# A change to a kernel

A Trainium2 kernel in raw Bass. Each change is traced through the code before it is run; then its result is given, and at the end why.

## The inputs

From the reference program:

~~~python
D_MODEL = 1024
BATCH = 1
SEQ = 128
DEPTH = 1
DEC_BATCH = 1
DEC_SEQ = 1024
PAST_LEN = 128
GRID_W = 64
CONV_WIDTH = 1024
HGRN_HEADS = 8
HGRN_DK = 128
HGRN_DV = 128
HGRN_KW = HGRN_HEADS * HGRN_DK
HGRN_VW = HGRN_HEADS * HGRN_DV
CHUNK = 32
N_EXPERTS = 16
EC_CAPACITY_FACTOR = 2
D_EXPERT = 1024
EPS = 1e-6
PROJ_WIDTHS = (CONV_WIDTH, CONV_WIDTH, CONV_WIDTH, HGRN_KW, HGRN_KW, HGRN_KW,
               HGRN_VW, HGRN_VW, D_MODEL, D_MODEL)
PROJ_TOTAL = sum(PROJ_WIDTHS)
kernel_name = "hybrid_diffusion_conv_hgrn2_ec_moe_step"
_drawn_inputs = setup_inputs
def setup_inputs(seed: int = 0) -> dict:
    key = jax.random.key(seed)
    ks = jax.random.split(key, 24)
    n = jax.random.normal
    D = D_MODEL
    return {
        'x_prompt': n(ks[0], (BATCH, SEQ, D), jnp.float32),
        'x_sample': n(ks[1], (DEC_BATCH, DEC_SEQ, D), jnp.float32),
        'state_hgrn': 0.5 * n(ks[2], (DEC_BATCH, DEPTH, 2, HGRN_HEADS, HGRN_DK, HGRN_DV), jnp.float32),
        'c': n(ks[3], (DEC_BATCH, D), jnp.float32),
        'c_ctx': n(ks[4], (D,), jnp.float32),
        'w_ada': 0.5 * D ** -0.5 * n(ks[5], (DEPTH, D, 6 * D), jnp.float32),
        'b_ada': 0.02 * n(ks[6], (DEPTH, 6 * D), jnp.float32),
        'norm1': 1.0 + 0.05 * n(ks[7], (DEPTH, D), jnp.float32),
        'w_in': D ** -0.5 * n(ks[8], (DEPTH, D, PROJ_TOTAL), jnp.float32),
        'conv_w': 0.5 * n(ks[9], (DEPTH, 3, CONV_WIDTH), jnp.float32),
        'conv_b': 0.02 * n(ks[10], (DEPTH, CONV_WIDTH), jnp.float32),
        'hgrn_lb': 0.1 * n(ks[11], (2, DEPTH + 1, HGRN_KW), jnp.float32),
        'hgrn_onorm': 1.0 + 0.05 * n(ks[12], (DEPTH, HGRN_VW), jnp.float32),
        'w_out_a': CONV_WIDTH ** -0.5 * n(ks[13], (DEPTH, CONV_WIDTH, D), jnp.float32),
        'w_out_b': HGRN_VW ** -0.5 * n(ks[14], (DEPTH, HGRN_VW, D), jnp.float32),
        'w_o': D ** -0.5 * n(ks[15], (DEPTH, D, D), jnp.float32),
        'norm2': 1.0 + 0.05 * n(ks[16], (DEPTH, D), jnp.float32),
        'w_router': D ** -0.5 * n(ks[17], (DEPTH, D, N_EXPERTS), jnp.float32),
        'w_e_gate': D ** -0.5 * n(ks[18], (DEPTH, N_EXPERTS, D, D_EXPERT), jnp.float32),
        'w_e_up': D ** -0.5 * n(ks[19], (DEPTH, N_EXPERTS, D, D_EXPERT), jnp.float32),
        'w_e_down': D_EXPERT ** -0.5 * n(ks[20], (DEPTH, N_EXPERTS, D_EXPERT, D), jnp.float32),
        'final_norm': 1.0 + 0.05 * n(ks[21], (D,), jnp.float32),
    }
def setup_inputs(seed=0):
    import zlib
    import numpy as np
    out = dict(_drawn_inputs(seed))
    spreads = {}
    factors = {'state_hgrn': 8.0, 'conv_b': 8.0, 'hgrn_onorm': 8.0, 'norm2': 5.164}
    for name, (base, spread) in spreads.items():
        noise = np.random.default_rng([zlib.crc32(name.encode()), seed]).standard_normal(out[name].shape)
        drawn = base * np.exp(spread * noise) if base else spread * noise
        out[name] = __import__('jax').numpy.asarray(drawn.astype(out[name].dtype))
    for name, factor in factors.items():
        out[name] = (out[name] * factor).astype(out[name].dtype)
    return out
~~~

## The kernel

This version passes the check below. Parts that the changes do not touch are left out, as marked.

~~~python
from contextlib import ExitStack
import numpy as np
import concourse.bass as bass
from concourse import mybir
from concourse.alu_op_type import AluOpType as ALU
ACT = mybir.ActivationFunctionType
AX = mybir.AxisListType
F32 = mybir.dt.float32
F32R = mybir.dt.float32r
U32 = mybir.dt.uint32
BF16 = mybir.dt.bfloat16
ds = bass.ds
P = 128
D = 1024
KT = D // P
TL = 8
TN = TL + 1
CTX = TL
T = TN * P
NCH = 3
CH = T // NCH
# ... lines 22 to 26 left out
CAP_C = 2 * P // NE
EPS = 1e-6
PARTS = [(0, 0), (1, 0), (0, 1)]
W_SPLIT = 10 * NH
C_ID = 0
# ... lines 32 to 58 left out
def trunk(nc, x_prompt, x_sample, state, cond, c_ctx, w_ada, b_ada, norm1, w_in, conv_w, conv_b,
# ... lines 60 to 62 left out
    with ctx:
# ... lines 64 to 82 left out
        PS = [ctx.enter_context(nc.psum_tensor(f"bank{i}", [P, 512], F32)) for i in range(8)]
# ... lines 84 to 86 left out
        CST = keep("CST", [P, C_END])
        IDENT = CST[:, C_ID:C_ID + P]
# ... lines 89 to 127 left out
        LBS = pro("LBS", [16, P])
        XT = pro("XT", [P, 2, D])
        XJ = pro("XJ", [P, D])
        XN = pro("XN", [P, 2, D])
# ... lines 132 to 137 stand in the diff
        rows_in = sem("rows_in")
        lbi_in = sem("lbi_in")
        ada_in = [sem(f"ada_in{i}") for i in range(4)]
        x_in_s = [sem(f"x_in{i}") for i in range(2)]
# ... lines 142 to 153 left out
        sq_done = sem("sq_done")
        rs_ln = sem("rs_ln")
        rs_done = sem("rs_done")
        xn_done = sem("xn_done")
        xt_t = sem("xt_t")
        xt_dve = sem("xt_dve")
        xt_act = sem("xt_act")
# ... lines 161 to 164 left out
        w_in_v = w_in[0].rearrange("(k p) n -> p k n", p=P)
        XI, BG, CG, Q, ZF, ZB, IV, OG, GA, GB = (i * D for i in range(10))
        def wload(eng, slot, src, col):
            eng.dma_start(W_FULL[:, slot, 1], src[:, :, ds(col, P)]).then_inc(weights_in[slot], 16)
        def normal_rows(t, half):
            return PS[4 + half + 2 * (t % 2)][:].rearrange("p (k n) -> p k n", k=4), \
                HT_FULL[:, 1, 4 * half:4 * half + 4, t * P:(t + 1) * P]
# ... lines 172 to 177 left out
        def opening_sync(sp):
# ... lines 179 to 184 left out
            sp.dma_start(AW[:, 0], w_ada_v[:, :, 0:512]).then_inc(ada_in[0], 16)
            sp.wait_ge(rows_zero, 2)
            for j in range(4):
                sp.dma_start(BIX[32 * j:32 * j + 2],
                             b_ada[0, 0:2 * D].rearrange("(b j i) -> j b i", j=4, i=P)[j].partition_broadcast(2)) \
                  .then_inc(rows_in, 16)
                sp.dma_start(NIX[32 * j:32 * j + 2],
                             norm1[0].rearrange("(b j i) -> j b i", j=4, i=P)[j].partition_broadcast(2)) \
# ... lines 193 to 202 stand in the diff
            act.dma_start(CWR[0:3, :], conv_w[0]).then_inc(const_in, 16)
            act.dma_start(CWR[3:4, :], conv_b).then_inc(const_in, 16)
            act.dma_start(CWR[4:5, :], onorm).then_inc(const_in, 16)
            act.wait_ge(cond_in, 32)
            nc.scalar.activation(CE[:], CR[:], ACT.Exp, scale=-1.0).then_inc(cond_act, 1)
            act.wait_ge(cond_act, 1)
            nc.scalar.activation(CE[:], CE[:], ACT.Ln, bias=1.0).then_inc(cond_act, 1)
            act.wait_ge(cond_act, 2)
# ... lines 211 to 233 stand in the diff
            high(0)
            act.wait_ge(mod_ct, 1)
# ... lines 236 to 241 stand in the diff
                        ins = nc.scalar.activation(h, h, ACT.Identity, bias=SH1T[:, k, c:c + 1],
                                                   scale=A1T[:, k, c:c + 1])
                ins.then_inc(full_act, 1)
                act.wait_ge(full_dve, n + 1)
                nc.scalar.activation(HT[:, 0, 0:4, cols], HT_FULL[:, 1, 0:4, cols], ACT.Copy).then_inc(h_hi, 1)
                act.wait_ge(full_act, n + 1)
# ... lines 248 to 253 stand in the diff
                for k in range(KT):
                    for j in range(4):
                        ins = nc.tensor.matmul(PS[1][32 * j:32 * j + 2, b * P:(b + 1) * P], CT[:, k, :],
# ... lines 257 to 271 stand in the diff
                ins = nc.tensor.transpose(PS[0][:, 2 * k:2 * k + 2], CR[:, k * P:(k + 1) * P],
                                          IDENT[0:2, 0:2])
            for k in range(KT):
                ins = nc.tensor.transpose(PS[0][:, 16 + 5 * k:21 + 5 * k], CWR[:, k * P:(k + 1) * P],
                                          IDENT[0:5, 0:5])
            ins.then_inc(cond_t, 1)
            pe.wait_ge(lb_step, 7)
            for j in range(2):
                ins = nc.tensor.transpose(PS[2][:, 16 * j:16 * j + 16], LBO[:, j, :], IDENT[0:16, 0:16])
            ins.then_inc(lb_t, 1)
# ... lines 282 to 291 stand in the diff
                ins = nc.tensor.transpose(PS[3][:, b * P:(b + 1) * P], MODX[:, b, :], IDENT)
            ins.then_inc(mod_t, 1)
        def opening_vector(dve):
            nc.vector.memset(PS[1][:], 0.0).then_inc(rows_zero, 1)
# ... lines 296 to 304 left out
            nc.vector.tensor_tensor(CR[:], CR[:], CE[:], ALU.mult).then_inc(cond_silu, 1)
# ... lines 306 to 310 left out
            nc.vector.tensor_tensor(LBO[:, 0, :], LBI[:, 0, :], LBM[:], ALU.mult).then_inc(lb_step, 1)
            dve.wait_ge(lb_step, 6)
            nc.vector.tensor_scalar(LBO[:, 1, :], LBO[:, 0, :], -1.0, 1.0, ALU.mult, ALU.add) \
# ... lines 314 to 317 left out
            dve.wait_ge(lb_t, 1)
            for j in range(2):
                nc.vector.tensor_copy(CW[:, :, 5 + 2 * j:7 + 2 * j],
# ... lines 321 to 337 stand in the diff
                                    BIX[:].rearrange("p b i -> p (b i)"), ALU.add).then_inc(mod_fix, 1)
            dve.wait_ge(mod_fix, 1)
            nc.vector.scalar_tensor_tensor(MODX[:, 2:4], MODX[:, 2:4], 1.0, NIX[:],
                                           ALU.add, ALU.mult).then_inc(mod_fix, 1)
            dve.wait_ge(mod_t, 1)
            for dst, lo_ in ((SH1T, 0), (A1T, 256)):
                ins = nc.vector.tensor_copy(dst[:], PS[3][:, lo_:lo_ + 256].rearrange("p (k r) -> p k r", r=32)[:, :, 0:2])
            ins.then_inc(mod_ct, 1)
            def low(slot):
                dve.wait_ge(w_hi, slot + 1)
                nc.vector.tensor_tensor(W[:, slot, 1], W_FULL[:, slot, 1],
                                        W[:, slot, 0].bitcast(F32), ALU.subtract).then_inc(w_lo, 1)
# ... lines 350 to 355 stand in the diff
                        ins = nc.vector.tensor_scalar(h, h, A1T[:, k, c:c + 1], SH1T[:, k, c:c + 1],
                                                      ALU.mult, ALU.add)
                ins.then_inc(full_dve, 1)
                if n == 0:
                    low(0)
                for half in range(2):
                    ks = slice(4 * half, 4 * half + 4)
                    dve.wait_ge(h_hi, 2 * n + half + 1)
                    nc.vector.tensor_tensor(HT[:, 1, ks, cols], HT_FULL[:, 1, ks, cols],
# ... lines 365 to 370 stand in the diff
        def opening_gpsimd(pool):
            for t in range(2):
                pool.dma_start(XT[:, t], x_rows[t]).then_inc(x_in_s[t], 16)
            for t in range(2, TN):
                pool.wait_ge(xn_done, t - 1)
                pool.dma_start(XT[:, t % 2], x_rows[t]).then_inc(x_in_s[t % 2], 16)
# ... lines 377 to 400 left out
        CWP = br("CWP", [P, NCOL])
        DEC = br("DEC", [P, 2, TN])
        SSQ = br("SSQ", [P, 1])
        RST = br("RST", [P, 1])
# ... lines 405 to 411 stand in the diff
        NS = len(STEPS)
        assert NS % 2 == 0
        P1 = list(range(TL - 1)) + [CTX]
# ... lines 415 to 418 left out
        assert len(FILL) == TN and sum(FILL) == NS - len(F_STEPS)
        def fills():
            j = len(F_STEPS)
# ... lines 422 to 435 left out
        scanned = sem("scanned")
# ... lines 437 to 493 left out
        def expert_rows(eng, q):
            kind, e, kp = ORDER_W[q]
            src = w_e_v["dgu".index(kind)][:, e, 2 * kp:2 * kp + 2, :]
            eng.dma_start(WF[:, q % 8], src).then_inc(we_in[q % 8], 16)
# ... lines 498 to 506 left out
        SPLITS = [3, 4, 0, 1, 2, 3, 4, 0, 1, 2]
# ... lines 508 to 536 left out
        with nc.Block() as block:
            @block.sync
            def _(sp):
                opening_sync(sp)
                def head(g, last):
# ... lines 542 to 551 left out
                    def after(j):
# ... lines 553 to 562 left out
                        if n == NCH - 1 and kind in "xcbgh":
                            slot = "xcbgh".index(kind)
# ... lines 565 to 599 left out
            def _(pe):
                def product_step(g, j):
# ... lines 602 to 612 left out
                    slot = {"f": 0, "w": 1, "v": 2, "q": 3, "o": 4, "x": 0, "c": 1, "b": 2, "g": 3, "h": 4}[kind]
# ... lines 614 to 621 left out
                def values_t(g, n):
# ... lines 623 to 625 left out
                    for i in range(3):
                        ins = nc.tensor.transpose(PS[2 + n % 2][:, i * P:(i + 1) * P],
                                                  VT[:, n % 2, i * P:(i + 1) * P], IDENT)
                    ins.then_inc(v_t, 1)
                def keys_t(g, k):
# ... lines 631 to 635 left out
                    for d in range(2):
                        for i in range(2):
                            ins = nc.tensor.transpose(PS[3 - k % 2][:, (2 * d + i) * P:(2 * d + i + 1) * P],
                                                      KH[:, k % 2, d, i, :], IDENT)
# ... lines 640 to 685 left out
                def outputs_t(g, t):
                    pe.wait_ge(o_norm, g * TN + t + 1)
                    if t >= 2:
                        pe.wait_ge(ob_made, g * TN + t)
                    nc.tensor.transpose(PS[4 + t % 2][:, 0:P], ON[:, t % 2, :], IDENT).then_inc(o_t, 1)
                opening_tensor(pe)
                pe.sem_inc(o_t, 1)
# ... lines 693 to 698 stand in the diff
                    product_step(g, 9)
                    values_t(g, 2)
                    keys_t(g, 0)
                    product_step(g, 10)
# ... lines 703 to 717 left out
                    for t, js in enumerate(fills()):
# ... lines 719 to 733 left out
            def _(act):
                def high(g, i):
                    slot = SPLITS[i]
                    act.wait_ge(weights_in[slot], g * 32 + 16 * loads_of(slot, i))
                    nc.scalar.activation(W[:, slot, 0], W_FULL[:, slot, 1], ACT.Copy).then_inc(w_hi, 1)
                def sigmoid_z(g, i):
# ... lines 740 to 744 left out
                    nc.scalar.activation(b, PS[i % 2][:, 0:CH], ACT.Exp, scale=-1.0).then_inc(z_read, 1)
                    act.wait_ge(z_read, g * 6 + i + 1)
                    nc.scalar.activation(b, b, ACT.Ln, bias=1.0).then_inc(z_ln, 1)
                    if i:
                        log_f(g, i - 1)
# ... lines 750 to 756 stand in the diff
                    nc.scalar.activation(X[:, d, 3 * n:3 * n + 3, 1:XW],
                                         ZS[:, i % 2].rearrange("p (t w) -> p t w", w=P), ACT.Ln,
                                         bias=CWP[:, 5 + d:6 + d], scale=CWP[:, 7 + d:8 + d]).then_inc(lf_made, 1)
                def values(g, n):
                    act.wait_ge(v_t, g * 3 + n + 1)
                    nc.scalar.activation(V[:, 3 * n:3 * n + 3].rearrange("p t n -> p (t n)"),
                                         PS[2 + n % 2][:, 0:CH], ACT.Copy).then_inc(v_made, 1)
                def keys_exp(g, k):
                    if k == 0:
                        act.wait_ge(scanned, g * 6 + 6)
                        nc.scalar.activation(DEC[:].unsqueeze(3), X[:, :, :, P:XW], ACT.Exp)
# ... lines 768 to 771 left out
                    nc.scalar.activation(KH[:, k % 2, 0], KH[:, k % 2, 0], ACT.Exp)
                    nc.scalar.activation(KH[:, k % 2, 1], X[:, 1, group_tiles(k, 1), 0:P], ACT.Exp).then_inc(kh_exp, 1)
                def keys(g, k):
# ... lines 775 to 777 left out
                    nc.scalar.activation(KHT[:, k % 2].rearrange("p i n -> p (i n)"), PS[3 - k % 2][:],
                                         ACT.Copy).then_inc(kht_made, 1)
                def level_exp(g, m, d):
# ... lines 781 to 784 left out
                    nc.scalar.activation(e[:, BACK], e[:, NEAR], ACT.Exp, scale=-1.0).then_inc(e_back, 1)
                    act.wait_ge(e_back, i + 1)
                    nc.scalar.activation(e[:, NEAR:BACK], e[:, NEAR:BACK], ACT.Exp).then_inc(e_exp, 1)
                def edge_exp(g, m):
# ... lines 789 to 791 left out
                    nc.scalar.activation(G[:, m % 2, 0, EDGE, cols].rearrange("p (t w) -> p t w", w=P),
                                         X[:, 0, t0:t0 + n, 1:XW], ACT.Exp)
                    nc.scalar.activation(G[:, m % 2, 1, EDGE, cols], G[:, m % 2, 1, EDGE, cols],
                                         ACT.Exp).then_inc(edge_e, 1)
                def sigmoid_qo(g, j):
# ... lines 797 to 803 left out
                    nc.scalar.activation(b, PS[j % 2][:, 0:CH], ACT.Exp, scale=-1.0).then_inc(qo_exp, 1)
                    act.wait_ge(qo_exp, g * 6 + i + 1)
                    nc.scalar.activation(b, b, ACT.Ln, bias=1.0).then_inc(qo_ln, 1)
                    act.wait_ge(qo_ln, g * 6 + i + 1)
                    nc.scalar.activation(b, b, ACT.Exp, scale=-1.0).then_inc(qo_sig, 1)
                def sigmoid_gate(g, j):
# ... lines 810 to 816 left out
                    nc.scalar.activation(b, PS[j % 2][:, 0:CH], ACT.Exp, scale=-1.0).then_inc(gate_read, 1)
                    act.wait_ge(gate_read, g * 6 + i + 7)
                    nc.scalar.activation(b, b, ACT.Ln, bias=1.0).then_inc(gate_ln, 1)
                    act.wait_ge(gate_ln, g * 6 + i + 1)
                    nc.scalar.activation(b, b, ACT.Exp, scale=-1.0).then_inc(gate_sig, 1)
                def conv_act(g, j):
                    kind, i = STEPS[j]
                    if kind == "x":
# ... lines 825 to 827 left out
                        nc.scalar.activation(CU[:, i % 2], PS[j % 2][:, 0:CH], ACT.Copy).then_inc(x_read, 1)
                    elif kind == "c":
# ... lines 830 to 832 left out
                        nc.scalar.activation(CC[:, i % 2], CU[:, i % 2], ACT.Identity, bias=CWP[:, 3:4],
                                             scale=CWP[:, 1:2]).then_inc(tap1, 1)
                def o_rstd(g, t):
# ... lines 836 to 838 left out
                    nc.scalar.activation(SQJ[:], PS[2 + t % 2][:, 0:P], ACT.Square, accum_out=SSQ[:]).then_inc(o_sq, 1)
                    act.wait_ge(o_sq, g * TN + t + 1)
                    nc.scalar.activation(SSQ[:], SSQ[:], ACT.Ln, bias=EPS, scale=1.0 / P).then_inc(o_ln, 1)
# ... lines 842 to 844 left out
                    nc.scalar.activation(RST[:], SSQ[:], ACT.Exp, scale=-0.5).then_inc(o_rs, 1)
# ... lines 846 to 852 left out
                with act.Fori(0, NH) as g:
# ... lines 854 to 884 left out
                    for t, js in enumerate(fills()):
# ... lines 886 to 901 left out
            def _(dve):
                def low(g, i):
                    slot = SPLITS[i]
                    dve.wait_ge(w_hi, g * 10 + i + 4)
# ... lines 906 to 917 stand in the diff
                def value_read(g, n):
                    dve.wait_ge(product, g * NS + 6 + n + 1)
                    if n >= 2:
                        dve.wait_ge(v_t, g * 3 + n - 1)
                    nc.vector.tensor_copy(VT[:, n % 2], PS[n % 2][:, 0:CH]).then_inc(v_read, 1)
                def key_hat(g, k):
                    dve.wait_ge(kh_exp, g * 4 + k + 1)
                    for d in range(2):
                        kk = KK[:, d].rearrange("p (t n) -> p t n", n=P)[:, group_tiles(k, d)]
                        ins = nc.vector.tensor_tensor(KH[:, k % 2, d], KH[:, k % 2, d], kk, ALU.mult)
                    ins.then_inc(khat, 1)
                def silu_qo(g, j):
                    i = j - 9
                    kind, n = STEPS[j]
                    src = PS[j % 2][:, 0:CH]
                    dve.wait_ge(qo_sig, g * 6 + i + 1)
                    if kind == "q":
                        ins = nc.vector.tensor_tensor(QT[:, n * CH:(n + 1) * CH], src, QR[:, i % 2], ALU.mult)
                    else:
                        ins = nc.vector.scalar_tensor_tensor(OGT[:, n * CH:(n + 1) * CH], src,
                                                             CWP[:, 4:5], QR[:, i % 2], ALU.mult, ALU.mult)
                    ins.then_inc(qo_read, 1)
                def update(g, i):
# ... lines 941 to 946 left out
                    src = PS[4 + i % 2]
                    if s == CTX:
                        dve.wait_ge(head_stored, g + 1)
                        nc.vector.tensor_copy(SC[:].rearrange("p d v -> p (d v)"), src[:, 0:2 * P]) \
                          .then_inc(state_upd, 1)
                        return
                    for d in range(2):
                        here = tile_of(s, d)
                        there = here + (1 if d == 0 else -1)
                        ins = nc.vector.scalar_tensor_tensor(
                            SS[:, d, there, :], SS[:, d, here, :], DEC[:, d, here:here + 1],
                            src[:, d * P:(d + 1) * P], ALU.mult, ALU.add)
                    ins.then_inc(state_upd, 1)
                def diffs_back(g, m):
                    if m == 0:
                        dve.wait_ge(scanned, g * 6 + 6)
# ... lines 963 to 966 left out
                def decayed(g, m, d):
# ... lines 968 to 971 left out
                    nc.vector.tensor_tensor(e[:, NEAR], e[:, NEAR], q, ALU.mult)
                    nc.vector.tensor_tensor(e[:, BACK], e[:, BACK], k, ALU.mult)
                    for level, size in ((QUARTER, 64), (HALF, P)):
# ... lines 975 to 977 left out
                        nc.vector.tensor_tensor(el[:, :, 0:w], el[:, :, 0:w], first[:, :, 0:w], ALU.mult)
                        ins = nc.vector.tensor_tensor(el[:, :, w:size], el[:, :, w:size], second[:, :, w:size], ALU.mult)
                    ins.then_inc(g_made, 1)
                def edges(g, m):
# ... lines 982 to 985 left out
                    nc.vector.tensor_tensor(e, e, q, ALU.mult).then_inc(edge_made, 1)
                def mask(g, t):
# ... lines 988 to 991 left out
                    nc.vector.tensor_tensor(SM2[:], PS[6 + t % 2][:, 0:2 * P].rearrange("p (d n) -> p d n", d=2), m,
                                            ALU.mult).then_inc(cut, 1)
# ... lines 994 to 1003 left out
                def gated(g, t):
# ... lines 1005 to 1009 left out
                    nc.vector.tensor_tensor(OB[:, t % 2], PS[4 + t % 2][:, 0:P], OGT[:, t * P:(t + 1) * P],
                                            ALU.mult).then_inc(ob_made, 1)
                def conv_dve(g, j):
# ... lines 1013 to 1015 left out
                    if kind == "c":
                        dve.wait_ge(product, g * NS + j + 1)
                        dve.wait_ge(x_read, g * 3 + i + 1)
                        nc.vector.tensor_tensor(u, u, PS[j % 2][:, 0:CH], ALU.mult).then_inc(cg_read, 1)
                    if kind == "b":
# ... lines 1021 to 1041 left out
                        nc.vector.tensor_tensor(y, c, PS[j % 2][:, 0:CH], ALU.mult).then_inc(bg_read, 1)
# ... lines 1043 to 1048 left out
                with dve.Fori(0, NH) as g:
# ... lines 1050 to 1091 left out
                    for t, js in enumerate(fills()):
# ... lines 1093 to 1111 left out
                        for i in SPLIT_AT_T.get(t, ()):
                            low(g, i)
                    gated(g, TN - 1)
            @block.gpsimd
# ... lines 1116 to 1122 stand in the diff
                    nc.gpsimd.tensor_tensor(KH[:, k % 2, 0], xs[:, :, P:XW].to_broadcast([P, 2, P]), xs[:, :, 1:XW],
                                            ALU.subtract).then_inc(kh_diff, 1)
                def diffs_ahead(g, m):
                    if m >= 2:
                        pool.wait_ge(scores, g * TN + 2 * m - 2)
                    level_diffs(nc.gpsimd, diff_f, g, m, 0)
                def edge_back(g, m):
                    t0, n = PAIRS[m]
                    if m == 0:
                        pool.wait_ge(scanned, g * 6 + 6)
# ... lines 1133 to 1162 left out
        YO = nc.alloc_sbuf_tensor_at("YO", [P, 2, KT, T], F32R, offset=HT_OFF)
        mg = Region(nc, after_h, hi - KT * T * 4)
        YO_FULL = nc.alloc_sbuf_tensor_at("YO_FULL", [P, 2, KT, T], F32, offset=HT_OFF)
        OBL_FULL = nc.alloc_sbuf_tensor_at("OBL_FULL", [P, KT, T], F32, offset=mg.at)
        OBL = mg("OBL", [P, KT, T], F32R)
# ... lines 1168 to 1192 left out
        with nc.Block() as block:
            @block.sync
            def _(sp):
# ... lines 1196 to 1211 left out
                for b in range(4, NB):
# ... lines 1213 to 1216 left out
                    if b == KT + 3:
                        for slot in range(4):
                            sp.dma_start(WED[:, slot], w_o_v[:, :, slot * GW:(slot + 1) * GW]).then_inc(wo_in, 16)
# ... lines 1220 to 1232 left out
            def _(pe):
# ... lines 1234 to 1243 left out
                for p in range(2):
                    for s in range(2):
                        for m in range(4):
                            for n in range(NCH):
# ... lines 1248 to 1254 left out
                                for i, (a, b) in enumerate(PARTS):
                                    src = OBL[:] if (p, b) == (1, 1) else YO[:, b]
# ... lines 1257 to 1267 left out
            def _(act):
                def chunk(i):
                    cols = slice(i % NCH * CH, (i % NCH + 1) * CH)
                    src = YO_FULL[:, 1] if i < NCH else OBL_FULL[:]
# ... lines 1272 to 1274 left out
                    nc.scalar.activation(YO[:, 0, :, cols], src[:, :, cols], ACT.Copy).then_inc(ch_hi, 1)
# ... lines 1276 to 1285 left out
                for b in range(3, NB):
                    act.wait_ge(weights_in[b % 4], 16 * (2 * NH + 1 + b // 4))
                    nc.scalar.activation(W[:, b % 4, 0], W_FULL[:, b % 4, 1], ACT.Copy).then_inc(w_hi, 1)
# ... lines 1289 to 1298 left out
            def _(dve):
                def chunk(i):
                    cols = slice(i % NCH * CH, (i % NCH + 1) * CH)
                    if i < NCH:
                        dst, full = YO[:, 1, :, cols], YO_FULL[:, 1, :, cols]
                    else:
                        dst, full = OBL[:, :, cols], OBL_FULL[:, :, cols]
# ... lines 1306 to 1328 left out
                def mod_rows(b):
# ... lines 1330 to 1334 left out
                    if b == 11:
                        dve.wait_ge(am_row, 12)
                        nc.vector.scalar_tensor_tensor(BI[0:98, 8:12], BI[0:98, 8:12], 1.0, NI[0:98],
                                                       ALU.add, ALU.mult).then_inc(am_fix, 1)
# ... lines 1339 to 1384 left out
        SMX = mx("SMX", [P, 3, TN])
# ... lines 1386 to 1426 left out
        with nc.Block() as block:
            @block.sync
            def _(sp):
                for i, dst in enumerate((G1, SH2, A2)):
                    for c in range(2):
                        sp.dma_start(dst[:, c], mod_d[c, i].partition_broadcast(P)).then_inc(modv_in, 16)
# ... lines 1433 to 1479 left out
            def _(pe):
# ... lines 1481 to 1518 left out
                def affinity_t(i):
# ... lines 1520 to 1523 left out
                    nc.tensor.transpose(PS[7][0:NE, 0:P], TA[:, t, 0:NE], IDENT).then_inc(aff_t, 1)
# ... lines 1525 to 1543 left out
            def _(act):
                def mix_high(i):
# ... lines 1546 to 1548 left out
                    nc.scalar.activation(MH[:, i % 2], MIX[:, :, t * P:(t + 1) * P], ACT.Copy).then_inc(mix_hi, 1)
                act.wait_ge(wo_in, 64)
                mix_high(0)
                for slot in range(4):
                    nc.scalar.activation(WOH[:, slot], WED[:, slot], ACT.Copy).then_inc(wo_hi, 1)
                mix_high(1)
                for i in range(TN + 1):
                    if i < TN:
# ... lines 1557 to 1560 left out
                        nc.scalar.activation(MH_FULL[:, i % 2], X1[:, i % 2], ACT.Square,
                                             accum_out=RS2[:, 0, i:i + 1]).then_inc(n2_sq, 1)
                        act.wait_ge(n2_sq, i + 1)
                        nc.scalar.activation(RS2[:, 0, i:i + 1], RS2[:, 0, i:i + 1], ACT.Ln, bias=EPS,
                                             scale=1.0 / D).then_inc(n2_ln, 1)
                        act.wait_ge(n2_ln, i + 1)
                        nc.scalar.activation(RS2[:, 1, i:i + 1], RS2[:, 0, i:i + 1], ACT.Exp,
                                             scale=-0.5).then_inc(n2_rs, 1)
                        if i + 2 < TN:
                            mix_high(i + 2)
                    if i >= 1:
# ... lines 1572 to 1574 left out
                        nc.scalar.activation(LEX[:, (i - 1) % 2], PS[6][:, 0:NE], ACT.Exp,
                                             bias=SMX[:, 0, i - 1:i], accum_out=SMX[:, 1, i - 1:i]) \
                          .then_inc(lg_exp, 1)
                    if i < TN:
                        if i:
                            act.wait_ge(logits, i)
                        for h in range(2):
                            act.wait_ge(h2_t, 2 * i + h + 1)
                            nc.scalar.activation(H2T[:, 4 * h:4 * h + 4, :].rearrange("p k n -> p (k n)"),
                                                 PS[4 + h][:], ACT.Copy).then_inc(h2_sb, 1)
            @block.vector
            def _(dve):
# ... lines 1587 to 1592 left out
                def residual(i):
# ... lines 1594 to 1596 left out
                    for h in range(2):
# ... lines 1598 to 1602 left out
                        nc.vector.tensor_tensor(X1[:, i % 2, cols], PS[2 * (i % 2) + h][:], G1[:, c, cols],
                                                ALU.mult).then_inc(x1_g, 1)
                def scaled(i):
# ... lines 1606 to 1610 left out
                    nc.vector.scalar_tensor_tensor(H2[:, i % 2], X1[:, i % 2], RS2[:, 1, i:i + 1], A2[:, c],
                                                   ALU.mult, ALU.mult).then_inc(h2_a, 1)
# ... lines 1613 to 1616 left out
                def softmax_end(i):
# ... lines 1618 to 1622 left out
                    nc.vector.tensor_scalar(TA[:, ORDER[i], 0:NE], LEX[:, i % 2], SMX[:, 2, i:i + 1], None,
                                            ALU.mult).then_inc(aff_made, 1)
# ... lines 1625 to 1641 left out
                for slot in range(4):
                    dve.wait_ge(wo_hi, slot + 1)
# ... lines 1644 to 1667 left out
                nc.vector.tensor_tensor(CUM[:], CUM[:], SEL[:], ALU.mult).then_inc(pos_made, 1)
# ... lines 1669 to 1751 left out
        with nc.Block() as block:
# ... lines 1753 to 1804 left out
            def _(pe):
# ... lines 1806 to 1834 left out
                def slot(q):
# ... lines 1836 to 1902 left out
                for j in range(4):
                    rows = slice(32 * j, 32 * j + CAP_C)
# ... lines 1905 to 1907 left out
            def _(act):
                def high(q):
# ... lines 1910 to 1912 left out
                    nc.scalar.activation(WH[:, q % NR_], WF[:, q % 8], ACT.Copy).then_inc(h_made, 1)
                def rows_high(e):
                    for h in range(2):
# ... lines 1916 to 1918 left out
                        nc.scalar.activation(XH[:, e % 2, 4 * h:4 * h + 4], PS[h][:].rearrange("p (k n) -> p k n", k=4),
                                             ACT.Copy).then_inc(xh_made, 1)
                def hidden_high(e):
                    if e:
                        done(act, "d", e - 1)
                    for h in range(2):
                        act.wait_ge(hid_t, 3 * e + h + 1)
                        nc.scalar.activation(HH[:, 4 * h:4 * h + 4], PS[2 + h][:].rearrange("p (k n) -> p k n", k=4),
                                             ACT.Copy).then_inc(hh_made, 1)
                    act.wait_ge(hid_t, 3 * e + 3)
                    nc.scalar.activation(HC[:], PS[7][:, 0:GW].rearrange("p (c n) -> p c n", c=2),
                                         ACT.Copy).then_inc(hh_made, 1)
                def sigmoid(e):
# ... lines 1932 to 1935 left out
                    for b, src in parts:
                        nc.scalar.activation(b, src, ACT.Exp, scale=-1.0).then_inc(g_exp, 1)
                    for i, b in enumerate((SG[:], SGC[:])):
                        act.wait_ge(g_exp, 3 * e + i + 2)
                        nc.scalar.activation(b, b, ACT.Ln, bias=1.0).then_inc(g_ln, 1)
                    for i, b in enumerate((SG[:], SGC[:])):
                        act.wait_ge(g_ln, 2 * e + i + 1)
                        nc.scalar.activation(b, b, ACT.Exp, scale=-1.0).then_inc(g_sig, 1)
# ... lines 1944 to 1961 left out
                for t in range(TN):
# ... lines 1963 to 1965 left out
                    nc.scalar.activation(SG[:], residual_tile(t), ACT.Square, accum_out=RS3[:, 0, t:t + 1]).then_inc(f_sq, 1)
                    act.wait_ge(f_sq, t + 1)
                    nc.scalar.activation(RS3[:, 0, t:t + 1], RS3[:, 0, t:t + 1], ACT.Ln, bias=EPS,
                                         scale=1.0 / D).then_inc(f_ln, 1)
                    act.wait_ge(f_ln, t + 1)
                    nc.scalar.activation(RS3[:, 1, t:t + 1], RS3[:, 0, t:t + 1], ACT.Exp,
                                         scale=-0.5).then_inc(f_rs, 1)
            @block.vector
            def _(dve):
# ... lines 1975 to 1981 left out
                def numbers(e):
# ... lines 1983 to 1991 left out
                    nc.vector.tensor_scalar(TOK4[:], PS[6][:, 392:393], PS[6][:, 393:394], 4.0,
                                            ALU.add, ALU.mult).then_inc(tok4, 1)
# ... lines 1994 to 2077 left out
                def scale(t):
# ... lines 2079 to 2120 left out
~~~

## The check

Each version is built for the chip and then run in the instruction-level simulator with its race detector on. The run must end, and the outputs must be finite and agree with the reference within bounds. A version can fail by a data race, a semaphore race, a deadlock, NaN or inf, wrong values, a read of memory that it has not written, or a refusal by the build. The simulator fills memory that was never written with NaN and refuses most reads of bytes that still belong to an earlier tile. The race detector takes semaphore waits and drains, with what follows from them, as order. Queue order serves between TensorE's matmuls and transposes, except in the row-tile case below; on another engine it does not order a compute instruction's write after an earlier compute instruction's read, whatever the distance. It also counts as data races, when nothing orders them, two engines on one PSUM bank and 32-partition quadrant, reads included; two matmuls from different row tiles of one tiling mode into one bank and quadrant; and two Pool instructions in which different Q7 cores both read or both write the same 16 partitions, the cores being counted from each operand's start partition. A wait on an engine's compute instruction covers its earlier compute instructions. Most reads of SBUF or PSUM bytes last written under another tensor's name are refused, padding included.

## Change 1, to the kernel above

~~~diff
--- before.py
+++ after.py
@@ -132,6 +132,7 @@
         XS = pro("XS", [P, TN])
         XR = pro("XR", [P, TN])
         w_ada_v = w_ada[0].rearrange("(k p) n -> p k n", p=P)
+        EARLY = TN - 2
         x_rows = [x_sample[0, t * P:(t + 1) * P, :] for t in range(TL)] + [x_prompt[0]]
         cond_in = sem("cond_in")
         rows_zero = sem("rows_zero")
@@ -193,10 +194,11 @@
                   .then_inc(rows_in, 16)
             for b in range(1, 4):
                 sp.dma_start(AW[:, b], w_ada_v[:, :, b * 512:(b + 1) * 512]).then_inc(ada_in[b], 16)
-            for slot, off in enumerate((ZF, ZB, IV)):
-                wload(sp, slot, w_in_v, off)
+            wload(sp, 0, w_in_v, ZF)
+            sp.wait_ge(ada_in[2], 16)
+            wload(sp, 1, w_in_v, ZB)
             sp.wait_ge(cond_ct, 1)
-            for slot, off in ((3, Q), (4, OG)):
+            for slot, off in ((2, IV), (3, Q), (4, OG)):
                 wload(sp, slot, w_in_v, off)
         def opening_act(act):
             act.preload_act_table_set("natural_log_exp_and_others")
@@ -211,23 +213,27 @@
             nc.scalar.activation(CE[:], CE[:], ACT.Exp, scale=-1.0).then_inc(cond_act, 1)
             act.wait_ge(lb_step, 3)
             nc.scalar.activation(LBI[:], LBI[:], ACT.Exp).then_inc(lb_exp, 1)
-            for t in range(TN + 1):
-                if t < TN:
-                    act.wait_ge(x_in_s[t % 2], 16 * (t // 2 + 1))
-                    if t:
-                        act.wait_ge(sq_done, t)
-                    nc.scalar.activation(XJ[:], XT[:, t % 2], ACT.Square,
-                                         accum_out=XS[:, t:t + 1]).then_inc(sq_done, 1)
-                    act.wait_ge(sq_done, t + 1)
-                    nc.scalar.activation(XS[:, t:t + 1], XS[:, t:t + 1], ACT.Ln, bias=EPS,
-                                         scale=1.0 / D).then_inc(rs_ln, 1)
-                    act.wait_ge(rs_ln, t + 1)
-                    nc.scalar.activation(XR[:, t:t + 1], XS[:, t:t + 1], ACT.Exp,
-                                         scale=-0.5).then_inc(rs_done, 1)
+            def row_rstd(t):
+                act.wait_ge(x_in_s[t % 2], 16 * (t // 2 + 1))
+                if t:
+                    act.wait_ge(sq_done, t)
+                nc.scalar.activation(XJ[:], XT[:, t % 2], ACT.Square,
+                                     accum_out=XS[:, t:t + 1]).then_inc(sq_done, 1)
+                act.wait_ge(sq_done, t + 1)
+                nc.scalar.activation(XS[:, t:t + 1], XS[:, t:t + 1], ACT.Ln, bias=EPS,
+                                     scale=1.0 / D).then_inc(rs_ln, 1)
+                act.wait_ge(rs_ln, t + 1)
+                nc.scalar.activation(XR[:, t:t + 1], XS[:, t:t + 1], ACT.Exp,
+                                     scale=-0.5).then_inc(rs_done, 1)
+            def rows_out(t):
+                src, dst = normal_rows(t, 1)
+                act.wait_ge(xt_t, 2 * t + 2)
+                nc.scalar.activation(dst, src, ACT.Copy).then_inc(xt_act, 1)
+            for t in range(EARLY):
+                row_rstd(t)
                 if t > 0:
-                    src, dst = normal_rows(t - 1, 1)
-                    act.wait_ge(xt_t, 2 * t)
-                    nc.scalar.activation(dst, src, ACT.Copy).then_inc(xt_act, 1)
+                    rows_out(t - 1)
+            rows_out(EARLY - 1)
             def high(slot):
                 act.wait_ge(weights_in[slot], 16)
                 nc.scalar.activation(W[:, slot, 0], W_FULL[:, slot, 1], ACT.Copy).then_inc(w_hi, 1)
@@ -236,6 +242,7 @@
             act.sem_inc(gate_read, 6)
             for n in range(NCH):
                 cols = slice(n * CH, (n + 1) * CH)
+                act.wait_ge(xt_act, TN if n == NCH - 1 else EARLY)
                 for k in range(4, KT):
                     for lo_, hi_, c in chunk_parts(n):
                         h = HT_FULL[:, 1, k, lo_:hi_]
@@ -248,6 +255,21 @@
                 nc.scalar.activation(HT[:, 0, 4:KT, cols], HT_FULL[:, 1, 4:KT, cols], ACT.Copy).then_inc(h_hi, 1)
                 if n < 2:
                     high(1 + n)
+                if n == 0:
+                    row_rstd(EARLY)
+                    row_rstd(EARLY + 1)
+                    rows_out(EARLY)
+                if n == 1:
+                    rows_out(EARLY + 1)
+        def rows(pe, t):
+            pe.wait_ge(xn_done, t + 1)
+            for half in range(2):
+                if t >= 2:
+                    pe.wait_ge(xt_act if half else xt_dve, t - 1)
+                for k in range(4 * half, 4 * half + 4):
+                    ins = nc.tensor.transpose(PS[4 + half + 2 * (t % 2)][:, (k % 4) * P:(k % 4 + 1) * P],
+                                              XN[:, t % 2, k * P:(k + 1) * P], IDENT)
+                ins.then_inc(xt_t, 1)
         def opening_tensor(pe):
             def ada(b):
                 pe.wait_ge(ada_in[b], 16)
@@ -257,15 +279,6 @@
                                                AW[:, b, k, j * P:(j + 1) * P],
                                                start=(k == 0), stop=(k == KT - 1))
                 ins.then_inc(ada_mm, 1)
-            def rows(t):
-                pe.wait_ge(xn_done, t + 1)
-                for half in range(2):
-                    if t >= 2:
-                        pe.wait_ge(xt_act if half else xt_dve, t - 1)
-                    for k in range(4 * half, 4 * half + 4):
-                        ins = nc.tensor.transpose(PS[4 + half + 2 * (t % 2)][:, (k % 4) * P:(k % 4 + 1) * P],
-                                                  XN[:, t % 2, k * P:(k + 1) * P], IDENT)
-                    ins.then_inc(xt_t, 1)
             pe.wait_ge(const_in, 64)
             pe.wait_ge(cond_silu, 1)
             for k in range(KT):
@@ -282,10 +295,10 @@
             pe.wait_ge(cond_ct, 1)
             pe.wait_ge(rows_zero, 1)
             t = 0
-            for b, n in enumerate((2, 3, 3, 1)):
+            for b, n in enumerate((2, 3, EARLY - 5, 0)):
                 ada(b)
                 for i in range(n):
-                    rows(t)
+                    rows(pe, t)
                     t += 1
             pe.wait_ge(mod_fix, 2)
             for b in range(4):
@@ -321,17 +334,21 @@
                                       PS[2][:, 16 * j:16 * j + 16].rearrange("p (d c) -> p c d", d=2))
             nc.vector.tensor_scalar(CW[:, :, 9:11], PS[2][:, 16:32].rearrange("p (d c) -> p c d", d=2),
                                     -1.0, None, ALU.mult).then_inc(lb_ct, 1)
-            for t in range(TN + 1):
-                if t < TN:
-                    dve.wait_ge(rs_done, t + 1)
-                    if t >= 2:
-                        dve.wait_ge(xt_t, 2 * (t - 1))
-                    nc.vector.tensor_scalar(XN[:, t % 2], XT[:, t % 2], XR[:, t:t + 1], None,
-                                            ALU.mult).then_inc(xn_done, 1)
+            def row_scale(t):
+                dve.wait_ge(rs_done, t + 1)
+                if t >= 2:
+                    dve.wait_ge(xt_t, 2 * (t - 1))
+                nc.vector.tensor_scalar(XN[:, t % 2], XT[:, t % 2], XR[:, t:t + 1], None,
+                                        ALU.mult).then_inc(xn_done, 1)
+            def rows_out(t):
+                src, dst = normal_rows(t, 0)
+                dve.wait_ge(xt_t, 2 * t + 1)
+                nc.vector.tensor_copy(dst, src).then_inc(xt_dve, 1)
+            for t in range(EARLY):
+                row_scale(t)
                 if t > 0:
-                    src, dst = normal_rows(t - 1, 0)
-                    dve.wait_ge(xt_t, 2 * t - 1)
-                    nc.vector.tensor_copy(dst, src).then_inc(xt_dve, 1)
+                    rows_out(t - 1)
+            rows_out(EARLY - 1)
             dve.wait_ge(rows_in, 128)
             dve.wait_ge(ada_mm, 4)
             nc.vector.tensor_tensor(MODX[:].rearrange("p b i -> p (b i)"), PS[1][:],
@@ -350,6 +367,7 @@
             dve.wait_ge(mod_ct, 1)
             for n in range(NCH):
                 cols = slice(n * CH, (n + 1) * CH)
+                dve.wait_ge(xt_dve, TN if n == NCH - 1 else EARLY)
                 for k in range(4):
                     for lo_, hi_, c in chunk_parts(n):
                         h = HT_FULL[:, 1, k, lo_:hi_]
@@ -365,6 +383,12 @@
                                             HT[:, 0, ks, cols].bitcast(F32), ALU.subtract).then_inc(h_lo, 1)
                 if n < 2:
                     low(1 + n)
+                if n == 0:
+                    row_scale(EARLY)
+                    row_scale(EARLY + 1)
+                    rows_out(EARLY)
+                if n == 1:
+                    rows_out(EARLY + 1)
             dve.wait_ge(xt_act, TN)
             for i in range(2):
                 nc.vector.memset(PS[6 + i][:, 0:2 * P], 0.0)
@@ -405,7 +429,7 @@
         SQJ = br("SQJ", [P, P])
         SGT = QR
         EDGE, NEAR, QUARTER, HALF, BACK = range(5)
-        F_STEPS = [(kind, n) for kind in "fwvqo" for n in range(NCH)]
+        F_STEPS = [(kind, n) for n in range(NCH) for kind in "fw"] + [(kind, n) for kind in "vqo" for n in range(NCH)]
         A_STEPS = [(kind, n) for n in range(NCH) for kind in "xcb"]
         G_STEPS = [(kind, n) for kind in "gh" for n in range(NCH)]
         STEPS = F_STEPS + A_STEPS + G_STEPS
@@ -693,6 +717,8 @@
                 for g in range(NH):
                     for j in range(8):
                         product_step(g, j)
+                        if g == 0 and j < 2:
+                            rows(pe, EARLY + j)
                     values_t(g, 0)
                     product_step(g, 8)
                     values_t(g, 1)
@@ -750,7 +776,7 @@
                     act.wait_ge(z_ln, g * 6 + i + 1)
                     nc.scalar.activation(b, b, ACT.Exp, scale=-1.0).then_inc(z_sig, 1)
                 def log_f(g, i):
-                    d, n = i // NCH, i % NCH
+                    d, n = i % 2, i // 2
                     act.wait_ge(z_sig, g * 6 + i + 1)
                     if i == 0:
                         act.wait_ge(cols_made, g + 1)
@@ -906,12 +932,12 @@
                     nc.vector.tensor_tensor(W[:, slot, 1], W_FULL[:, slot, 1],
                                             W[:, slot, 0].bitcast(F32), ALU.subtract).then_inc(w_lo, 1)
                 def key_z(g, i):
-                    d, n = i // NCH, i % NCH
+                    d, n = i % 2, i // 2
                     dve.wait_ge(z_sig, g * 6 + i + 1)
                     nc.vector.tensor_scalar(KK[:, d, n * CH:(n + 1) * CH], ZS[:, i % 2], CWP[:, 9 + d:10 + d],
                                             CWP[:, 7 + d:8 + d], ALU.mult, ALU.add).then_inc(k_made, 1)
                 def sums(g, i):
-                    d, n = i // NCH, i % NCH
+                    d, n = i % 2, i // 2
                     dve.wait_ge(lf_made, g * 6 + i + 1)
                     x = X[:, d, 3 * n:3 * n + 3].rearrange("p t w -> p (t w)")
                     nc.vector.tensor_tensor_scan(x, RM[:], x, 0.0, ALU.mult, ALU.add).then_inc(scanned, 1)
@@ -1116,7 +1142,7 @@
             def _(pool):
                 def tail_diff(g, k):
                     if k == 0:
-                        pool.wait_ge(scanned, g * 6 + 3)
+                        pool.wait_ge(scanned, g * 6 + 5)
                     if k >= 2:
                         pool.wait_ge(kh_t, g * 4 + k - 1)
                     xs = X[:, 0, group_tiles(k, 0)]
~~~

### Trace

1. Inventory, in diff order.
 - `EARLY = TN - 2` = 7.
 - Sync: slot 1 load now follows `ada_in[2]`; slot 2 load moves behind `cond_ct`.
 - Scalar opening: the loop splits into `row_rstd` and `rows_out`. Tiles 0..6 run first; tiles 7 and 8 run inside the chunk loop at n=0 and n=1. New wait on `xt_act`.
 - Tensor: `rows(pe, t)` leaves `opening_tensor`; counts are (2, 3, 2, 0). Tiles 7 and 8 follow product steps 0 and 1 of head 0.
 - Vector opening: same split, new wait on `xt_dve`.
 - `F_STEPS`: f and w now alternate per chunk.
 - `log_f`, `key_z`, `sums`: d = i % 2, n = i // 2.
 - Pool `tail_diff`: `scanned` threshold 3 becomes 5.

2. Sync. Each `weights_in[slot]` still receives one opening increment of 16. `ada_in[2]` is incremented by the same queue's DMA issued before the wait. `cond_ct` depends on the conditioning inputs and the Tensor transposes, not on slot 2. `high(2)` waits for `weights_in[2]` at 16. Nothing is circular here.

3. Tile counts. 2+3+2+0 = 7, so Tensor does tiles 0..6 before `mod_fix`. Scalar and Vector evacuate 0..5 in the loop and 6 by `rows_out(EARLY - 1)`. `xt_t` stands at 14, and `xt_dve` and `xt_act` at 7, so `mod_ct` can be reached without tiles 7 and 8.

4. Chunk coverage. CH = 384 is three tiles: chunk 0 holds tiles 0..2, chunk 1 holds 3..5, chunk 2 holds 6..8. Chunks 0 and 1 need six tiles, and EARLY = 7 covers them. Chunk 2 waits for `xt_act` or `xt_dve` at 9 on the engine that owns each half. The raw transposed values are therefore complete before the modulation.

5. Does the late input path order its buffers? Pool loads tile 7 into XT[1] after `xn_done` 6 (tile 5 scaled), and tile 8 into XT[0] after `xn_done` 7. `row_rstd(7)` waits for `x_in_s[1]` at 64, the fourth load into that slot (1, 3, 5, 7). `row_rstd(8)` waits for `x_in_s[0]` at 80, the fifth. XJ is rewritten after `sq_done` 7 and then 8. The in-place statistic steps keep their `sq_done` and `rs_ln` waits.

6. XN and PSUM reuse. `row_scale(7)` waits for `xt_t` 12, the end of tile 5's reads of XN[1]; `row_scale(8)` waits for 14, tile 6. `rows(pe, 7)` writes banks 6 and 7 after `xt_dve` and `xt_act` reach 6, so tile 5 is out. `rows(pe, 8)` writes banks 4 and 5 after both reach 7. Products 0 and 1 use banks 0 and 1. Bank 1's earlier modulation read is covered by Tensor's `mod_fix` wait, and so are Vector's earlier reads of bank 0.

7. Is there a cycle at n=0? Scalar publishes h_hi 1 and 2 and `high(1)`, then computes both rstds, then waits for `xt_t` 16. Vector publishes `low(0)`, h_lo 1 and 2, `low(1)`, scales 7 and 8, then waits for 15. Tensor's product 0 needs chunk 0 and slot 0, both ready by then; `rows(pe, 7)` needs `xn_done` 8, also ready. `xt_t` reaches 16 and both engines proceed.

8. At n=1 Scalar and Vector exchange `full_dve` 2, `full_act` 2 and h_hi 3 and 4, finish slot 2's split, then wait for `xt_t` 18 and 17. Tensor reaches `rows(pe, 8)` after product 1, which uses chunk 0 and slot 1, already split at n=0. The wait lines of `product_step` are left out. If its h wait goes by n, h_lo 2 suffices; if it went by j < 3, product 1 would ask for h_lo 4, which Vector gives before `rows_out(8)`. Either form moves forward. At n=2 both counters reach 9.

9. Final bank clears. Vector's memsets of banks 6 and 7 follow `xt_act` 9, covering Scalar's reads of bank 7. Vector's own read of bank 6 in `rows_out(7)` must be known complete too, as queue order would not serve; its wait for h_hi 3 at n=1 already shows it, since Scalar passed `full_dve` 2 first. The new `dve.wait_ge(xt_dve, TN)` at n=2 covers it as well.

10. Names and writes into HT. Late `rows_out` writes `HT_FULL` columns 896..1151 of chunk 2. Products 0 and 1 read `HT` in columns 0..383, disjoint. Chunk 2 is modulated under `HT_FULL` and then copied and subtracted into `HT`; names remain consistent.

11. Step mapping. The first six steps are f0, w0, f1, w1, f2, w2. The helpers give i=0 (0,0), 1 (1,0), 2 (0,1), 3 (1,1), 4 (0,2), 5 (1,2), which agrees. ZS and the product banks still alternate by i % 2 and six z products precede v. CWP columns are selected by d. The scan over three tiles starts from 0.0 inside one chunk, so a changed chunk order carries nothing over.

12. Who reads X early? `tail_diff` reads X[:, 0] only; its last scan is i=4, and `scanned` is then 5. The old count 3 would have missed chunks 1 and 2. `keys_exp`, `diffs_back` and `edge_back` wait for six. `diffs_ahead` passes direction 0 for m=0; direction 0 is complete at 5, though the printed lines do not show where the call stands after `tail_diff`.

13. Weight slots in later heads. Slot 0's last use moves from step 2 to step 4, slot 1 stays at 5. The `slot` dictionary and the printed `if n == NCH - 1 and kind in "xcbgh"` go by kind and n, which would follow the new order. The f and w reload lines and the placement of `high` in Scalar's head loop are left out. A numeric step there could race or block; nothing printed shows one.

14. Could block tensors alias XT, XN or XJ while tiles 7 and 8 are live? Formerly `mod_ct` implied that all nine rows were finished; now it implies seven. A left-out Pool or sync write into the overlaid region guarded only by `mod_ct` would race. Scalar's ZS and X writes and Vector's KK writes come after their openings, where `xt_t` 18 or 17 and `full_dve`/`full_act` 3 are passed. `xt_t` 17 on Vector is only half of tile 8's reads, but its wait for `xt_act` 9 implies 18. The Pool and sync writes before the first scans are not printed, so this stays the open exposure.

15. Weighing. Every printed wait closes: late rows, banks, counters, mapping and the raised `scanned` threshold. The riskiest new access is the late rewrite and read of XN by `rows(pe, 8)`, closed by `xn_done` 9, `xt_t` 14 and, for the chunk that uses it, `xt_act`/`xt_dve` at TN. The forecast is a pass, with a data race from a hidden write over the opening's buffers as the main alternative.

Verdict before the run: it passes the check (chance of passing: 70 in 100).

### Result

The version passed the check. It also gave the right result on a Trainium2 chip.

## Why change 1 passed

A near version failed with a data race:

~~~text
RaceCondition: Single-core race (core 0)
READ(HT_FULL_57) without proper synchronization with prior op WRITE(HT_FULL_57) which is Activation instruction #58, but this READ is only synchronized with Activation instructions through #54.
Prior Instruction I-9178 : ACT Activation wait:S[xt_t]>=18 out=[dt.float32@HT_FULL_57_set+14848:[[18432, 128], [1152, 4], [1, 128]]] in=[dt.float32@bank5_set:[[512, 128], [1, 512]], 0, 1, 0] func=ActivationFunctionType.Copy  update:S[xt_act]++1
[cut]
~~~

From that version to this one:

~~~diff
--- before.py
+++ after.py
@@ -243,4 +243,5 @@
             for n in range(NCH):
                 cols = slice(n * CH, (n + 1) * CH)
+                act.wait_ge(xt_act, TN if n == NCH - 1 else EARLY)
                 for k in range(4, KT):
                     for lo_, hi_, c in chunk_parts(n):
@@ -367,4 +368,5 @@
             for n in range(NCH):
                 cols = slice(n * CH, (n + 1) * CH)
+                dve.wait_ge(xt_dve, TN if n == NCH - 1 else EARLY)
                 for k in range(4):
                     for lo_, hi_, c in chunk_parts(n):
~~~

The fragile place is the handover of tile 8. After the split, Scalar's `rows_out(EARLY + 1)` writes the upper half of tile 8 into `HT_FULL` at the end of n = 1, after that trip's `act.wait_ge(full_act, n + 1)`. The chunk n = 2 then modulates those bytes in place on the same engine. Before the change all nine copies preceded that `full_act` wait, which covered them. The Trainium skill's VectorE page says that same-engine program order does not make a read-after-write safe; the message fits a checker that demands a wait on Scalar too.

`act.wait_ge(xt_act, TN if n == NCH - 1 else EARLY)` asks for 9 at n = 2 and closes it. The near version lacks this line. Its message names the write into `HT_FULL` from `bank5_set` that waits for `xt_t` 18, at element 14848 = 9216 + 4 * 1152 + 1024: plane 1, k = 4, column 1024, which is tile 8. The reader is only synchronized through Activation #54, while the write is #58. The reader is not printed; likely it is Scalar's own `nc.scalar.activation(h, h, ...)` for n = 2.

Vector has the same shape: `rows_out(EARLY + 1)` follows the `h_hi` waits of n = 1, and `dve.wait_ge(xt_dve, TN if n == NCH - 1 else EARLY)` covers it. That half failing alone is not run.

The trace in hindsight. The forecast was right. Step 4 decided it: chunk 2 waits for 9 on the engine that owns each half. Step 15 then named a less fitting riskiest access, the XN read by `rows(pe, 8)`; the near run shows that the risk is the `HT_FULL` copy read back on its own engine.

One step is false. Step 12: "The old count 3 would have missed chunks 1 and 2". In the new order the scans i = 0, 1, 2 are (d, n) = (0, 0), (1, 0), (0, 1), so count 3 misses only chunk 2 of direction 0.

Steps 8, 12, 13 and 14 left doubts on left-out lines: the h wait of `product_step`, the place of `diffs_ahead`, weight reloads, and overlaid buffers. The pass settles these for the simulator's check; the chip run separately gave right results.

To carry over. When a producer is moved later on its own engine, past a wait that used to cover it, check that another wait that covers its completion, or an explicit drain, stands between it and the same engine's next read of those bytes.
